# A change to a kernel

A Trainium2 kernel in Tile for eight cores. Each change is traced through the code before it is run; then its result is given, and at the end why.

## The inputs

From the reference program:

~~~python
D_MODEL = 1024
BATCH = 1
SEQ = 256
DEPTH = 1
N_ATTN_HEADS = 8
ATTN_HEAD_DIM = 64
ATTN_WIDTH = N_ATTN_HEADS * ATTN_HEAD_DIM
MOBA_BLOCK = 256
MOBA_TOPK = 3
Q_BLOCK = 128
GMLP_GROUPS = 8
GMLP_GROUP_DIM = 64
GMLP_WIDTH = GMLP_GROUPS * GMLP_GROUP_DIM
GMLP_CHUNK = 128
IN_SPLITS = (ATTN_WIDTH, 2 * ATTN_WIDTH, 3 * ATTN_WIDTH,
             3 * ATTN_WIDTH + GMLP_WIDTH, 3 * ATTN_WIDTH + 2 * GMLP_WIDTH,
             3 * ATTN_WIDTH + 2 * GMLP_WIDTH + D_MODEL)
IN_COLS = 3 * ATTN_WIDTH + 2 * GMLP_WIDTH + 2 * D_MODEL
PEER_HEADS = 8
PEER_N_KEYS = 128
PEER_N_EXPERTS = PEER_N_KEYS * PEER_N_KEYS
PEER_QUERY_DIM = 256
PEER_HALF = PEER_QUERY_DIM // 2
PEER_TOPK = 16
PEER_TOKEN_BLOCK = 128
ALPHA = float((2.0 * DEPTH) ** 0.25)
BETA = float((8.0 * DEPTH) ** -0.25)
LN_EPS = 1e-5
kernel_name = 'moba_gmlp_peer_deepnorm_adaln_block'
_drawn_inputs = setup_float32
def setup_float32(seed: int = 0) -> dict:
    key = jax.random.key(0)
    ks = jax.random.split(key, 24)
    L, D = DEPTH, D_MODEL
    nrm = lambda k, shape, s: jax.random.normal(k, shape, jnp.float32) * s
    return {
        'x': nrm(ks[0], (BATCH, SEQ, D), 1.0),
        'c': nrm(ks[1], (BATCH, D), 1.0),
        'w_cond': nrm(ks[2], (L, D, 6 * D), 0.2 * D ** -0.5),
        'b_cond': nrm(ks[3], (L, 6 * D), 0.01),
        'w_in': nrm(ks[4], (L, D, IN_COLS), D ** -0.5),
        'w_attn_up': nrm(ks[5], (L, ATTN_WIDTH, D), ATTN_WIDTH ** -0.5),
        'w_gmlp_up': nrm(ks[6], (L, GMLP_WIDTH, D), GMLP_WIDTH ** -0.5),
        'w_out': nrm(ks[7], (L, D, D), BETA * D ** -0.5),
        'sgu_ln_g': 1.0 + nrm(ks[8], (L, GMLP_GROUPS, GMLP_GROUP_DIM), 0.02),
        'sgu_ln_b': nrm(ks[9], (L, GMLP_GROUPS, GMLP_GROUP_DIM), 0.02),
        'w_spatial': nrm(ks[10], (L, GMLP_GROUPS, GMLP_CHUNK, GMLP_CHUNK), 0.5 * GMLP_CHUNK ** -0.5),
        'b_spatial': 1.0 + nrm(ks[11], (L, GMLP_GROUPS, GMLP_CHUNK), 0.02),
        'ln1_g': 1.0 + nrm(ks[12], (L, D), 0.02),
        'ln1_b': nrm(ks[13], (L, D), 0.02),
        'w_peer_q': nrm(ks[14], (L, D, PEER_HEADS * PEER_QUERY_DIM), D ** -0.5),
        'peer_sub_keys': nrm(ks[15], (L, PEER_HEADS, 2, PEER_N_KEYS, PEER_HALF), PEER_HALF ** -0.5),
        'peer_u': nrm(ks[16], (L, PEER_N_EXPERTS, D), D ** -0.5),
        'peer_v': nrm(ks[17], (L, PEER_N_EXPERTS, D), BETA),
        'ln2_g': 1.0 + nrm(ks[18], (L, D), 0.02),
        'ln2_b': nrm(ks[19], (L, D), 0.02),
    }
def setup_float32(seed=0):
    import zlib
    import numpy as np
    out = dict(_drawn_inputs(seed))
    spreads = {}
    factors = {'sgu_ln_g': 15.884,
     'sgu_ln_b': 17.181,
     'b_spatial': 3.417,
     'ln2_g': 24.55,
     'ln2_b': 23.992}
    for name, (base, spread) in spreads.items():
        noise = np.random.default_rng([zlib.crc32(name.encode()), seed]).standard_normal(out[name].shape)
        drawn = base * np.exp(spread * noise) if base else spread * noise
        out[name] = __import__('jax').numpy.asarray(drawn.astype(out[name].dtype))
    for name, factor in factors.items():
        out[name] = (out[name] * factor).astype(out[name].dtype)
    return out
def setup_inputs():
    return {k: jnp.asarray(v).astype(jnp.bfloat16) for k, v in setup_float32(0).items()}
~~~

## The kernel

This version passes the check below.

~~~python
import ml_dtypes
import numpy as np
from concourse import mybir, bass
AX = ("core_a", "core_b", "hbm")
RG = [list(range(8))]
BF = mybir.dt.bfloat16
H = mybir.dt.float16
F32 = mybir.dt.float32
I32 = mybir.dt.int32
ALU = mybir.AluOpType
ACT = mybir.ActivationFunctionType
X_AXIS = mybir.AxisListType.X
ALPHA = float(2.0 ** 0.25)
EPS = 1e-5
NC = 60
def input_shard_spec():
    return {
        "c": (None, AX),
        "w_cond": (None, AX, None),
        "w_attn_up": (None, None, AX),
        "w_gmlp_up": (None, None, AX),
        "sgu_ln_g": (None, AX, None),
        "sgu_ln_b": (None, AX, None),
        "w_spatial": (None, AX, None, None),
        "b_spatial": (None, AX, None),
        "w_out": (None, AX, None),
        "w_peer_q": (None, None, AX),
        "peer_sub_keys": (None, AX, None, None, None),
        "peer_u": (None, AX, None),
        "peer_v": (None, AX, None),
    }
def _bias():
    q = np.arange(128)
    bias = np.full((8, 128, 384), -1e30, np.float32)
    for h in range(8):
        sl = 2.0 ** -(h + 1)
        for tile, off, nk in ((0, 0, 128), (1, 128, 256)):
            t = q[:, None] + 128 * tile
            k = np.arange(nk)[None, :]
            bias[h, :, off:off + nk] = np.where(t >= k, -sl * (t - k), -1e30)
    return bias.astype(ml_dtypes.bfloat16)
def _codes():
    code = [b for b in range(16)]
    code += [a * 16 + b for a in (1, 2, 3) for b in range(8)]
    code += [a * 16 + b for a in (4, 5, 6, 7) for b in range(3)]
    code += [a * 16 for a in range(8, 16)]
    assert len(code) == NC
    need = {a * 16 + b for a in range(16) for b in range(16) if (a + 1) * (b + 1) <= 16}
    assert need <= set(code)
    return code
def _consts():
    p = np.arange(128)
    ident = np.eye(128, dtype=np.float32)
    selm = (np.arange(136)[None, :] == 7 + 8 * (p[:, None] % 16)).astype(np.float32)
    qm = np.where(p[:, None] // 8 == p[None, :] // 8, 1.0 / 1024, 0.0).astype(np.float32)
    cd = np.broadcast_to(np.array(_codes(), dtype=np.float32), (128, NC))
    f = np.concatenate([selm, qm, cd], axis=1).astype(ml_dtypes.bfloat16)
    return ident.astype(ml_dtypes.bfloat16), f
def kernel(tc, ins, outs):
    nc = tc.nc
    V, S, G, T, Y = nc.vector, nc.scalar, nc.gpsimd, nc.tensor, nc.sync
    out = outs[0]
    id_np, cf_np = _consts()
    bias_t = nc.inline_tensor(_bias(), name="alibi_bias")
    id_t = nc.inline_tensor(id_np, name="const_id")
    cf_t = nc.inline_tensor(cf_np, name="const_f")
    SYNC = mybir.DependencyInfo(mybir.DependencyClass.Sync, mybir.DependencyReason.DATA)
    def after(inst, other):
        tc.add_manual_dep(inst.ins, other.ins.name, SYNC, reason="issue order of bulk loads")
        return inst
    from contextlib import ExitStack
    with ExitStack() as es:
        P1 = es.enter_context(tc.sbuf_pool(name="persist", bufs=1))
        UR = es.enter_context(tc.sbuf_pool(name="uraw", bufs=7))
        OH = es.enter_context(tc.sbuf_pool(name="oh", bufs=2))
        PSA = es.enter_context(tc.psum_pool(name="psa", bufs=2))
        PSW = es.enter_context(tc.psum_pool(name="psw", bufs=1))
        PSU = es.enter_context(tc.psum_pool(name="psu", bufs=2))
        PSB = es.enter_context(tc.psum_pool(name="psb", bufs=3))
        def sb(name, shape, dt, tag=None):
            return P1.tile(shape, dt, name=name, tag=tag or name)
        def ps(name, shape, dt=F32):
            return PSA.tile(shape, dt, name=name, tag="psa")
        def psu(name, shape, dt=F32):
            return PSU.tile(shape, dt, name=name, tag="psu")
        def psb(name, shape, dt=F32):
            return PSB.tile(shape, dt, name=name, tag="psb")
        modp1 = sb("modp1", [128, 16], F32)
        modp2 = [sb(f"modp2{j}", [128, (8, 24)[j]], F32) for j in range(2)]
        modr1 = sb("modr1", [128, 8, 16], F32)
        modr2 = [sb(f"modr2{j}", [128, 8, (8, 24)[j]], F32) for j in range(2)]
        cat = sb("cat", [128, 256], H)
        catr = sb("catr", [128, 8, 256], H)
        mrg = sb("mrg", [128, 256], H)
        h2 = sb("h2", [128, 8, 32], H)
        h2r = sb("h2r", [128, 8, 8, 32], H)
        info = [sb(f"info{h}", [48, 128], H) for h in range(2)]
        infor = [sb(f"infor{h}", [128, 3, 16], H) for h in range(2)]
        gs = [sb("gs0", [128, 8, 16, 16], H)]
        gr = [sb(f"gr{h}", [128, 8, 16, 16], H) for h in range(2)]
        pp = [sb(f"pp{h}", [128, 1024], H) for h in range(2)]
        pr0 = gr[0][:].rearrange("p s a b -> p (s a b)")[:, 0:1024].rearrange("p (s d) -> p s d", s=8)
        pr1 = [sb(f"pr1{i}", [128, n], H) for i, n in enumerate((512, 384, 128))]
        fin = [sb(f"fin{h}", [128, 128], BF) for h in range(2)]
        finr = [sb(f"finr{h}", [64, 8, 256], BF) for h in range(2)]
        shared = [modr1, catr, h2r] + modr2 + infor + gr + pr1 + finr
        cT = sb("cT", [128, 1], BF)
        S.dma_start(out=cT[:], in_=ins["c"][0].unsqueeze(1))
        x_sb = sb("x_sb", [128, 2, 1024], BF, "xw0")
        xd = ins["x"][0]
        Y.dma_start(out=x_sb[:, 0, :], in_=xd[0:128, :])
        Y.dma_start(out=x_sb[:, 1, :], in_=xd[128:256, :])
        wc = sb("wc", [128, 6144], BF, "big")
        S.dma_start(out=wc[:, 0:2048], in_=ins["w_cond"][0][:, 0:2048])
        identb = sb("identb", [128, 128], BF)
        Y.dma_start(out=identb[:], in_=id_t[:, :])
        vrow = sb("vrow", [16, 128], BF)
        Y.dma_start(out=vrow[:], in_=ins["b_cond"][0][0:2048].rearrange("(a p) -> a p", p=128))
        pid = Y.partition_id()
        wsrc = sb("wsrc", [128, 512], H)
        V.memset(wsrc[:], 0.0)
        onesb = sb("onesb", [1, 64], BF)
        G.memset(onesb[:], 1.0)
        negh = sb("negh", [128, 2], F32)
        G.memset(negh[:], -0.5)
        epst = sb("epst", [128, 1], F32)
        G.memset(epst[:], EPS)
        onesm = sb("onesm", [128, 128], BF)
        G.memset(onesm[:], 1.0 / 1024)
        ones1 = sb("ones1", [128, 128], BF)
        G.memset(ones1[:], 1.0)
        scr = sb("scr", [128, 1], F32)
        def rsqrt(o, v, n):
            V.tensor_scalar(o, v, EPS, None, op0=ALU.add)
            G.tensor_tensor(o, o, negh[:, 0:n], op=ALU.pow)
        cc = es.enter_context(tc.collective(replica_groups=RG, shared_outs=[t[:] for t in shared], sems=24))
        sem = cc.sems
        nx = [0]
        def xchg(dst, src, **kw):
            k = nx[0]
            nx[0] += 1
            inc = cc.remote_dma_broadcast_einops(dst, src, remote_sem=sem[k], **kw)
            cc.wait_inc(sem[k], inc, acquire=[dst])
        es.enter_context(tc.manual_schedule(engines={mybir.EngineType.PE, mybir.EngineType.DVE, mybir.EngineType.Activation, mybir.EngineType.Pool, mybir.EngineType.SP}))
        S.activation(scr[:], epst[:], ACT.Gelu)
        cth = sb("cth", [128, 1], F32)
        S.activation(cth[:], cT[:], ACT.Tanh, scale=0.5)
        cs = sb("cs", [128, 1], H)
        pwm = PSW.tile([128, 512], F32, name="pwm")
        def warm(n):
            for _ in range(n):
                T.matmul(pwm[:], wsrc[:, 0:128], wsrc[:], start=True, stop=True)
        for _ in range(5):
            T.matmul(pwm[:], wsrc[:, 0:128], x_sb[:, 1, 0:512], start=True, stop=True)
        vt_ps = psu("vt_ps", [128, 16], BF)
        T.transpose(vt_ps[:], vrow[:], identb[0:16, 0:16])
        vt8 = sb("vt8", [128, 48], F32)
        vg = sb("vg", [128, 16], F32)
        win = ins["w_in"][0].rearrange("(k p) c -> p k c", p=128)
        wqk = sb("wqk", [128, 8, 128], BF, "wqkd")
        wgu = sb("wgu", [128, 8, 64], BF)
        wvg = sb("wvg", [128, 8, 128], BF, "wvg_sE")
        wga = sb("wga", [128, 8, 128], BF, "wga_gt2r")
        wgg = sb("wgg", [128, 8, 128], BF, "wgg_x1z")
        Y.dma_start(out=wvg[:, :, 0:64], in_=win[:, :, bass.ds(pid * 64 + 1024, 64)])
        Y.dma_start(out=wvg[:, :, 64:128], in_=win[:, :, bass.ds(pid * 64 + 2048, 64)])
        xn = sb("xn", [128, 2, 1024], H, "xw1")
        st = sb("st", [128, 2, 2, 6], F32)
        mv = sb("mv", [128, 2, 2], F32)
        rs = sb("rs", [128, 2], F32)
        def xstats(i):
            for j in range(2):
                V.bn_stats(st[:, i, j, :], x_sb[:, i, 512 * j:512 * j + 512])
        def xaggr(i):
            V.bn_aggr(mv[:, i, :], st[:, i].rearrange("p a b -> p (a b)"))
            rsqrt(rs[:, i:i + 1], mv[:, i, 1:2], 1)
        def xnorm(i):
            V.tensor_scalar(xn[:, i, :], x_sb[:, i, :], mv[:, i, 0:1], rs[:, i:i + 1], op0=ALU.subtract, op1=ALU.mult)
        identh = sb("identh", [128, 128], H)
        xstats(0)
        nb = sb("nb", [128, 1], F32)
        V.scalar_tensor_tensor(cs[:], cth[:], 1.0, cT[:], op0=ALU.add, op1=ALU.mult)
        xaggr(0)
        G.tensor_scalar(nb[:], mv[:, 0, 0:1], rs[:, 0:1], -1.0, op0=ALU.mult, op1=ALU.mult)
        S.activation(xn[:, 0, :], x_sb[:, 0, :], ACT.Identity, scale=rs[:, 0:1], bias=nb[:])
        xstats(1)
        V.bn_aggr(mv[:, 1, :], st[:, 1].rearrange("p a b -> p (a b)"))
        V.tensor_scalar(vt8[:, 0:16], vt_ps[:], 0.125, None, op0=ALU.mult)
        rsqrt(rs[:, 1:2], mv[:, 1, 1:2], 1)
        V.tensor_scalar(vt8[:, 8:16], vt8[:, 8:16], 0.125, None, op0=ALU.add)
        pm1 = psu("pm1", [128, 16])
        for j in range(16):
            pm1_mm = T.matmul(pm1[:, j:j + 1], wc[:, 128 * j:128 * j + 128], cs[:], start=True, stop=True)
        warm(1)
        mp1 = V.scalar_tensor_tensor(modp1[:], pm1[:], 0.5, vt8[:, 0:16], op0=ALU.mult, op1=ALU.add)
        xchg(modr1[:], modp1[:], repeat="R p f -> S p R f")
        V.tensor_copy(identh[:], identb[:])
        xnorm(1)
        Y.dma_start(out=wqk[:, :, 0:64], in_=win[:, :, bass.ds(pid * 64, 64)])
        after(Y.dma_start(out=wqk[:, :, 64:128], in_=win[:, :, bass.ds(pid * 64 + 512, 64)]), mp1)
        wsp = sb("wsp", [128, 128], BF)
        Y.dma_start(out=wsp[:], in_=ins["w_spatial"][0, 0])
        bias = sb("bias", [128, 384], BF)
        Y.dma_start(out=bias[:], in_=bias_t[bass.ds(pid, 1), :, :].rearrange("a p f -> p (a f)"))
        bsp = sb("bsp", [1, 128], BF)
        sgb = sb("sgb", [128, 2, 64], BF)
        Y.dma_start(out=bsp[:], in_=ins["b_spatial"][0])
        Y.dma_start(out=wgu[:], in_=win[:, :, bass.ds(pid * 64 + 1536, 64)])
        Y.dma_start(out=wga[:], in_=win[:, :, bass.ds(pid * 128 + 2560, 128)])
        Y.dma_start(out=sgb[:, 0, :], in_=ins["sgu_ln_g"][0].broadcast_to([128, 64]))
        Y.dma_start(out=sgb[:, 1, :], in_=ins["sgu_ln_b"][0].broadcast_to([128, 64]))
        Y.dma_start(out=wgg[:], in_=win[:, :, bass.ds(pid * 128 + 3584, 128)])
        def load_wc(j):
            return Y.dma_start(out=wc[:, 2048 + 1024 * j:3072 + 1024 * j], in_=ins["w_cond"][0][:, 2048 + 1024 * j:3072 + 1024 * j])
        load_wc(0)
        wup = sb("wup", [128, 8, 128], BF, "wup_s2")
        Y.dma_start(out=wup[0:64], in_=ins["w_attn_up"][0].rearrange("(r p) c -> p r c", p=64))
        Y.dma_start(out=wup[64:128], in_=ins["w_gmlp_up"][0].rearrange("(r p) c -> p r c", p=64))
        xo = sb("xo", [32, 1024], BF)
        Y.dma_start(out=xo[:], in_=xd[bass.ds(pid * 32, 32), :])
        vraw = sb("vraw", [128, 6, 8], BF)
        Y.dma_start(out=vraw[:, 0:4, :], in_=ins["b_cond"][0][2048:6144].rearrange("(m p k) -> p m k", m=4, k=8))
        Y.dma_start(out=vraw[:, 4, :], in_=ins["ln1_g"][0].rearrange("(p k) -> p k", k=8))
        Y.dma_start(out=vraw[:, 5, :], in_=ins["ln1_b"][0].rearrange("(p k) -> p k", k=8))
        xb = [psb("xt0", [128, 2, 256], H), psb("xt1", [128, 2, 256], H), psu("xt2", [128, 2, 256], H), psu("xt3", [128, 1, 256], H), psb("xt4", [128, 1, 256], H)]
        xt = [xb[k // 2][:, k % 2] for k in range(6)] + [xb[3][:, 0], xb[4][:, 0]]
        for i in range(2):
            for k in range(8):
                T.transpose(xt[k][:, 128 * i:128 * i + 128], xn[:, i, 128 * k:128 * k + 128], identh[:])
        wspm = sb("wspm", [128, 128], BF)
        G.affine_select(wspm[:], wsp[:], pattern=[[-1, 128]], compare_op=ALU.is_ge, fill=0.0, base=0, channel_multiplier=1)
        ms1 = sb("ms1", [128, 16], F32)
        V.tensor_reduce(ms1[:], modr1[:].rearrange("p r c -> p c r"), axis=X_AXIS, op=ALU.add)
        hT = sb("hT", [128, 8, 256], H, "hTgs")
        for k in range(8):
            if k in (0, 1, 4, 5, 6):
                V.tensor_scalar(hT[:, k, :], xt[k], ms1[:, 8 + k:9 + k], ms1[:, k:k + 1], op0=ALU.mult, op1=ALU.add)
            else:
                S.activation(hT[:, k, :], xt[k], ACT.Identity, bias=ms1[:, k:k + 1], scale=ms1[:, 8 + k:9 + k])
        pvg = ps("pvg", [128, 2, 128])
        pqk = ps("pqk", [128, 256])
        KO = (0, 2, 1, 3, 4, 5, 6, 7)
        for n, k in enumerate(KO):
            for i in range(2):
                T.matmul(pvg[:, i, :], hT[:, k, 128 * i:128 * i + 128], wvg[:, k, :], start=(n == 0 and i == 0), stop=(n == 7), skip_group_check=True)
        for n, k in enumerate(KO):
            T.matmul(pqk[:], wqk[:, k, :], hT[:, k, :], start=(n == 0), stop=(n == 7))
        def zmm(po, w, ks=range(8)):
            for k in ks:
                T.matmul(po, w[:, k, :], hT[:, k, :], start=(k == 0), stop=(k == 7))
        pS = [psb(f"pS{i}", [128, 256]) for i in range(2)]
        QT = ((0, 128), (128, 256))
        for i, (o, n) in enumerate(QT):
            T.matmul(pS[i][:, 0:n], identb[:], bias[:, o:o + n], start=True, stop=False)
        pwt = psu("pwt", [128, 128], BF)
        T.transpose(pwt[:], wspm[:], identb[:])
        pgu = psu("pgu", [128, 256])
        zmm(pgu[64:128, :], wgu, range(3))
        gv = sb("gv", [128, 2, 64], F32)
        S.activation(gv[:], pvg[:, :, 64:128], ACT.Gelu)
        S.activation(scr[:], epst[:], ACT.Exp)
        st2 = sb("st2", [128, 2, 6], F32)
        mv2 = sb("mv2", [128, 2, 2], F32)
        rs2 = sb("rs2", [128, 2], F32)
        vv = sb("vv", [128, 2, 64], H)
        vvb = sb("vvb", [128, 2, 64], H)
        for i in range(2):
            V.bn_stats(st2[:, i, :], gv[:, i, :])
        qT = sb("qT", [64, 256], H)
        kT = sb("kT", [64, 256], H)
        vsb = sb("vsb", [128, 2, 64], H)
        wspT = sb("wspT", [128, 128], BF)
        V.tensor_scalar(qT[:], pqk[0:64, :], 0.125, None, op0=ALU.mult)
        V.tensor_copy(kT[:], pqk[64:128, :])
        V.tensor_copy(vsb[:], pvg[:, :, 0:64])
        V.tensor_copy(wspT[:], pwt[:])
        for i in range(2):
            V.bn_aggr(mv2[:, i, :], st2[:, i, :])
        rsqrt(rs2[:], mv2[:, :, 1], 2)
        for i, (o, n) in enumerate(QT):
            T.matmul(pS[i][:, 0:n], qT[:, 128 * i:128 * i + 128], kT[:, 0:n], start=False, stop=True)
        zmm(pgu[64:128, :], wgu, range(3, 8))
        pr_ = sb("pr_", [128, 384], F32)
        prb = sb("prb", [128, 384], H)
        mx = sb("mx", [128, 2], F32)
        sm = sb("sm", [128, 2], F32)
        ptp = [psb(f"ptp{i}", [128, n // 128, 128], H) for i, (o, n) in enumerate(QT)]
        ptb = sb("ptb", [128, 3, 128], H)
        for i, (o, n) in enumerate(QT):
            V.tensor_reduce(mx[:, i:i + 1], pS[i][:, 0:n], axis=X_AXIS, op=ALU.max, negate=True)
            S.activation(pr_[:, o:o + n], pS[i][:, 0:n], ACT.Exp, bias=mx[:, i:i + 1], accum_out=sm[:, i:i + 1])
        S.activation(scr[:], epst[:], ACT.Gelu)
        guT = sb("guT", [128, 256], F32)
        S.activation(guT[64:128, :], pgu[64:128, :], ACT.Gelu)
        def soft(i):
            o, n = QT[i]
            V.reciprocal(sm[:, i:i + 1], sm[:, i:i + 1])
            V.tensor_scalar(prb[:, o:o + n], pr_[:, o:o + n], sm[:, i:i + 1], None, op0=ALU.mult)
            for b in range(n // 128):
                j = o // 128 + b
                T.transpose(ptp[i][:, b, :], prb[:, 128 * j:128 * j + 128], identh[:])
        sg = sb("sg", [128, 2, 256], H)
        pgate = ps("pgate", [128, 256])
        def vvn(i):
            V.tensor_scalar(vv[:, i, :], gv[:, i, :], mv2[:, i, 0:1], rs2[:, i:i + 1], op0=ALU.subtract, op1=ALU.mult)
        psv = psu("psv", [128, 256])
        for i in range(2):
            T.matmul(psv[64:128, 128 * i:128 * i + 128], onesb[:], bsp[:], start=(i == 0), stop=False, skip_group_check=True)
        zmm(pgate[:], wga, range(3))
        soft(0)
        vvn(0)
        vvn(1)
        zmm(pgate[:], wga, range(3, 8))
        soft(1)
        pgate2 = psb("pgate2", [128, 256])
        V.tensor_tensor(vv[:], vv[:], sgb[:, 0:1, :].broadcast_to([128, 2, 64]), op=ALU.mult)
        V.tensor_copy(ptb[:, 0:1], ptp[0][:])
        V.tensor_tensor(vvb[:], vv[:], sgb[:, 1:2, :].broadcast_to([128, 2, 64]), op=ALU.add)
        V.tensor_copy(ptb[:, 1:3], ptp[1][:])
        for i in range(2):
            T.matmul(psv[64:128, 128 * i:128 * i + 128], vvb[:, i, :], wspT[:], start=False, stop=(i == 1), skip_group_check=True)
        pat = ps("pat", [64, 256])
        T.matmul(pat[:, 0:128], vsb[:, 0, :], ptb[:, 0, :], start=True, stop=True)
        T.matmul(pat[:, 128:256], vsb[:, 0, :], ptb[:, 1, :], start=True, stop=False)
        T.matmul(pat[:, 128:256], vsb[:, 1, :], ptb[:, 2, :], start=False, stop=True)
        V.tensor_tensor(cat[64:128, :], psv[64:128, :], guT[64:128, :], op=ALU.mult)
        xchg(catr[64:128], cat[64:128, :], repeat="R p f -> S p R f")
        cat_s = S.copy(cat[0:64, :], pat[:])
        xchg(catr[0:64], cat[0:64, :], repeat="R p f -> S p R f")
        wout = sb("wout", [128, 1024], BF, "wv")
        after(Y.dma_start(out=wout[:], in_=ins["w_out"][0]), cat_s)
        urs = {}
        VT = ((0,), (5,), (6,), (7,), (11,), (12, 13), (14, 15))
        vset = sum(VT, ())
        u_gate = [None]
        def u_dma(**kw):
            r = Y.dma_start(**kw)
            if u_gate[0] is not None:
                after(r, u_gate[0])
            return r
        def u_load(il):
            g0 = [g for g in VT if il in g]
            n = len(g0[0]) if g0 else 1
            t = UR.tile([128, 1024], BF, name="ur", tag="ur") if n == 1 else sb("ur2", [128, 1024 * n], BF, {12: "xw1", 14: "xw0"}[il])
            if not g0:
                urs[il] = t[:]
                return Y.dma_start(out=t[:], in_=ins["peer_u"][0][128 * il:128 * il + 128, :])
            for i in range(n):
                urs[il + i] = t[:, 1024 * i:1024 * i + 1024]
            for a in range(4):
                r = u_dma(out=t[32 * a:32 * a + 32].rearrange("p (g d) -> p g d", d=256),
                                in_=ins["peer_u"][0][128 * il:128 * il + 128 * n, 256 * a:256 * a + 256].rearrange("(g j) d -> j g d", j=32))
            return r
        def u_vt(il):
            V.transpose(uT[:, il].rearrange("p k e -> p (k e)").bitcast(F32).rearrange("p (b g j) -> p b g j", b=4, g=4),
                        urs[il].bitcast(F32).rearrange("p (g i b) -> p b g i", g=4, b=4))
        def u_st(il, k):
            if il not in vset:
                return uT[:, il, k, :]
            return uT[:, il].rearrange("p k e -> p (k e)").rearrange("p (b e two) -> p b e two", b=4, two=2)[:, k // 2, :, k % 2]
        vm = vt8[:, 16:48]
        G.tensor_scalar(vm, vraw[:, 0:4, :].rearrange("p m k -> p (m k)"), 0.125, None, op0=ALU.mult)
        for lo in (0, 16):
            G.tensor_scalar(vm[:, lo:lo + (16 if lo else 8)], vm[:, lo:lo + (16 if lo else 8)], 0.125, None, op0=ALU.add)
        G.tensor_copy(vg[:], vraw[:, 4:6, :].rearrange("p m k -> p (m k)"))
        zmm(pgate2[:], wgg)
        S.activation(sg[:, 0, :], pgate[:], ACT.Tanh, scale=0.5)
        S.activation(sg[:, 1, :], pgate2[:], ACT.Tanh, scale=0.5)
        mods = sb("mods", [128, 32], F32)
        def mod_send(g):
            lo, hi = ((0, 8), (8, 32))[g]
            pm2 = (psb if g else ps)("pm2", [128, hi - lo])
            for j in range(lo, hi):
                T.matmul(pm2[:, j - lo:j - lo + 1], wc[:, 1024 * (2 + j // 8) + j % 8:1024 * (3 + j // 8):8], cs[:], start=True, stop=True)
            r = V.scalar_tensor_tensor(modp2[g][:], pm2[:], 0.5, vt8[:, 16 + lo:16 + hi], op0=ALU.mult, op1=ALU.add)
            xchg(modr2[g][:], modp2[g][:], repeat="R p f -> S p R f")
            return r
        def mod_recv(g):
            lo, hi = ((0, 8), (8, 32))[g]
            V.tensor_reduce(mods[:, lo:hi], modr2[g][:].rearrange("p r c -> p c r"), axis=X_AXIS, op=ALU.add)
        after(load_wc(1), mod_send(0))
        load_wc(2)
        load_wc(3)
        u_load(0)
        def mat(nm, col):
            m = sb(nm, [128, 8, 32], H)
            G.tensor_copy(m[:], col.unsqueeze(2).broadcast_to([128, 8, 32]))
            return m
        g1m = mat("g1m", vg[:, 0:8])
        b1m = mat("b1m", vg[:, 8:16])
        x1z = sb("x1z", [128, 8, 2, 16, 4], H, "wgg_x1z")
        G.memset(x1z[:], 0.0)
        id32 = sb("id32", [128, 64], H)
        G.tensor_tensor(id32[:], identh[:, 0:64], identh[:, 64:128], op=ALU.add)
        G.tensor_tensor(id32[:, 0:32], id32[:, 0:32], id32[:, 32:64], op=ALU.add)
        nmask = sb("nmask", [128, 2, 128], I32)
        G.iota(nmask[:], pattern=[[0, 2], [1, 128]], base=0, channel_multiplier=0)
        aidx = sb("aidx", [128, 16, 16], H)
        G.iota(aidx[:], pattern=[[1, 16], [0, 16]], base=0, channel_multiplier=0, allow_small_or_imprecise_dtypes=True)
        iotax = sb("iotax", [128, 128, 8], H)
        G.iota(iotax[:], pattern=[[1, 128], [0, 8]], base=0, channel_multiplier=0, allow_small_or_imprecise_dtypes=True)
        pxo = psu("pxo", [128, 8, 32], BF)
        for k in range(8):
            T.transpose(pxo[:, k, :], xo[:, k::8], identb[0:32, 0:32])
        xoT = sb("xoT", [128, 8, 32], H)
        S.activation(xoT[:], pxo[:], ACT.Copy, scale=ALPHA)
        S.preload_act_table_set("natural_log_exp_and_others")
        pG = psb("pG", [128, 256])
        pA = psb("pA", [128, 256])
        for r in range(8):
            T.matmul(pG[:], wup[64:128, r, :], catr[64:128, r, :], start=(r == 0), stop=(r == 7))
        for r in range(8):
            T.matmul(pA[:], wup[0:64, r, :], catr[0:64, r, :], start=(r == 0), stop=(r == 7))
        warm(2)
        m1 = sb("m1", [128, 256], H)
        m2 = sb("m2", [128, 256], H)
        V.scalar_tensor_tensor(m2[:], sg[:, 1, :], 1.0, pG[:], op0=ALU.add, op1=ALU.mult)
        V.scalar_tensor_tensor(m1[:], sg[:, 0, :], 1.0, pA[:], op0=ALU.add, op1=ALU.mult)
        V.tensor_tensor(mrg[:], m1[:], m2[:], op=ALU.add)
        mod_recv(0)
        gt1h = sb("gt1h", [128, 8], F32)
        V.tensor_scalar(gt1h[:], mods[:, 0:8], 0.5, None, op0=ALU.mult)
        po = gs[0][:].rearrange("p s a b -> p s (a b)").rearrange("p s (k t) -> p s k t", k=8)
        por = gr[1][:].rearrange("p s a b -> p s (a b)").rearrange("p s (k t) -> p s k t", k=8)
        for q in range(4):
            pop = (psb if q % 2 == 0 else ps)("pop", [128, 2, 256])
            for j in range(2):
                T.matmul(pop[:, j, :], wout[:, 2 * q + j::8], mrg[:], start=True, stop=True)
            for j in range(2):
                k = 2 * q + j
                o, i = po[:, :, k, :], pop[:, j, :].rearrange("p (s t) -> p s t", s=8)
                if q % 2 == 0:
                    V.tensor_scalar(o, i, gt1h[:, k:k + 1], None, op0=ALU.mult)
                else:
                    S.activation(o, i, ACT.Copy, scale=gt1h[:, k:k + 1])
            if q % 2:
                xchg(por[:, :, 2 * q - 2:2 * q + 2, :], po[:, :, 2 * q - 2:2 * q + 2, :], rearrange="R p S k t -> S p R k t")
        mp_op = mod_send(1)
        after(u_load(1), mp_op)
        u_load(2)
        u_load(3)
        u_load(4)
        wq = sb("wq", [128, 8, 256], BF)
        uT = sb("uT", [128, 16, 8, 128], BF)
        pts = {}
        def u_tr(il):
            pts[il] = psu("upt", [128, 8, 128], BF)
            for k in range(8):
                T.transpose(pts[il][:, k, :], urs[il][:, k::8], identb[:])
        def u_ev(il, E):
            if E == "V":
                V.tensor_copy(uT[:, il], pts[il][:])
            else:
                S.copy(uT[:, il], pts[il][:])
        u_vt(0)
        warm(1)
        pO = [psb(f"pO{g}", [128, 4, 32]) for g in range(2)]
        for g in range(2):
            T.matmul(pO[g][:], identh[:], xoT[:, 4 * g:4 * g + 4, :], start=True, stop=False)
            for r in range(8):
                T.matmul(pO[g][:], identh[:], por[:, r, 4 * g:4 * g + 4, :], start=False, stop=(r == 7))
        def bc(v, n=8):
            return v.unsqueeze(2).broadcast_to([128, n, 32])
        def bcm(v):
            return v.unsqueeze(1).broadcast_to([128, 8, 32])
        def ln_T(nm, y, o, g, b, parts, after_mm):
            sq = sb(nm + "_sq", [128, 8, 32], BF)
            pst = ps(nm + "_st", [128, 32])
            pse = ps(nm + "_se", [128, 32])
            for lo, hi in parts(sq):
                for k in range(lo, hi):
                    T.matmul(pst[:], onesm[:], y[:, k, :], start=(k == 0), stop=(k == 7))
                for k in range(lo, hi):
                    T.matmul(pse[:], onesm[:], sq[:, k, :], start=(k == 0), stop=(k == 7))
            after_mm()
            mu2 = sb(nm + "_mu2", [128, 32], F32)
            muh = sb(nm + "_muh", [128, 32], H)
            va = sb(nm + "_va", [128, 32], F32)
            rd = sb(nm + "_rd", [128, 32], H)
            t = sb(nm + "_t", [128, 8, 32], H)
            hv = (slice(0, 4), slice(4, 8))
            S.activation(mu2[:], pst[:], ACT.Square)
            V.tensor_tensor(va[:], pse[:], mu2[:], op=ALU.subtract)
            S.activation(va[:], va[:], ACT.Ln, bias=epst[:])
            S.activation(rd[:], va[:], ACT.Exp, scale=-0.5)
            V.tensor_copy(muh[:], pst[:])
            for s_ in hv:
                V.tensor_tensor(t[:, s_], y[:, s_], bcm(muh[:])[:, s_], op=ALU.subtract)
            for s_ in hv:
                V.tensor_tensor(t[:, s_], t[:, s_], g[:, s_], op=ALU.mult)
            for s_ in hv:
                V.tensor_tensor(t[:, s_], t[:, s_], bcm(rd[:])[:, s_], op=ALU.mult)
            return [V.tensor_tensor(o[:, s_], t[:, s_], b[:, s_], op=ALU.add) for s_ in hv]
        yy = sb("yy", [128, 8, 32], H)
        def y1_parts(sq):
            for g in range(2):
                sl = slice(4 * g, 4 * g + 4)
                (S.copy if g else V.tensor_copy)(yy[:, sl], pO[g][:])
                S.activation(sq[:, sl], pO[g][:], ACT.Square)
                yield 4 * g, 4 * g + 4
        def y2_parts(sq):
            for g in range(2):
                sl = slice(4 * g, 4 * g + 4)
                V.tensor_tensor(sq[:, sl], yy[:, sl], yy[:, sl], op=ALU.mult)
                yield 4 * g, 4 * g + 4
        def mid1():
            u_tr(1)
            u_tr(2)
            warm(1)
        sc2m, sh2m = sb("sc2m", [128, 8, 32], H), sb("sh2m", [128, 8, 32], H)
        gt2c = sb("gt2c", [128, 8], H)
        ln_T("l1", yy[:], yy[:], g1m[:], b1m[:], y1_parts, mid1)
        Y.dma_start(out=wq[:], in_=ins["w_peer_q"][0].rearrange("(p k) c -> p k c", k=8))
        keys = sb("keys", [128, 2, 128], BF)
        Y.dma_start(out=keys[:], in_=ins["peer_sub_keys"][0, 0].rearrange("c n h -> n c h"))
        u_load(5)
        u_ev(1, "S")
        gt2r = sb("gt2r", [128, 2, 512], H, "wga_gt2r")
        def mid2():
            mod_recv(1)
            G.tensor_copy(gt2c[:], mods[:, 24:32])
            G.tensor_copy(sc2m[:], mods[:, 16:24].unsqueeze(2).broadcast_to([128, 8, 32]))
            G.tensor_copy(sh2m[:], mods[:, 8:16].unsqueeze(2).broadcast_to([128, 8, 32]))
            for c in range(4):
                G.tensor_copy(x1z[32 * c:32 * c + 32, :, :, :, c], yy[32 * c:32 * c + 32].rearrange("p k (h t) -> p k h t", h=2))
            u_tr(3)
            for d in range(2):
                for k in range(8):
                    T.matmul(pgt[d][:, k::8], gt2c[:, k:k + 1].broadcast_to([128, 128]), identh[:, 64 * d:64 * d + 64], start=True, stop=True)
        pgt = [psb(f"pgt{d}", [128, 512]) for d in range(2)]
        h2_op = ln_T("l2", yy[:], h2[:], sc2m[:], sh2m[:], y2_parts, mid2)
        for g in range(2):
            xchg(h2r[:, :, 4 * g:4 * g + 4, :], h2[:, 4 * g:4 * g + 4, :], repeat="R p k t -> S p R k t")
        u_ev(2, "S")
        u_ev(3, "S")
        u_tr(4)
        u_ev(4, "S")
        S.activation(scr[:], epst[:], ACT.Gelu)
        pkt = ps("pkt", [128, 2, 128], BF)
        for c in range(2):
            T.transpose(pkt[:, c, :], keys[:, c, :], identb[:])
        warm(4)
        kyT = sb("kyT", [128, 2, 128], BF)
        V.tensor_copy(kyT[:], pkt[:])
        u_vt(5)
        u_gate[0] = h2_op[1]
        u_load(6)
        u_gate[0] = None
        u_load(7)
        cf = sb("cf", [128, 264 + NC], BF)
        Y.dma_start(out=cf[:], in_=cf_t[:, :])
        for il in (8, 9, 10, 11, 12):
            u_load(il)
        g2b2 = sb("g2b2", [128, 2, 128], BF)
        for j, nm in enumerate(("ln2_g", "ln2_b")):
            Y.dma_start(out=g2b2[:, j, :], in_=ins[nm][0].rearrange("(c d) -> c d", c=8).unsqueeze(0).broadcast_to([16, 8, 128]))
        u_load(14)
        vw = sb("vw", [128, 16, 1024], BF, "wv")
        vq = [(d, q) for d in range(2) for q in range(4)]
        def v_load(n, gate=None):
            for _ in range(n):
                d, q = vq.pop(0)
                x = Y.dma_start(out=vw[:, 4 * q:4 * q + 4, 512 * d:512 * d + 512],
                                in_=ins["peer_v"][0][512 * q:512 * q + 512, 512 * d:512 * d + 512].rearrange("(a p) d -> p a d", p=128))
                if gate is not None:
                    after(x, gate)
                    gate = None
        v_load(2)
        cdi = sb("cdi", [128, 2, NC], I32)
        G.tensor_copy(cdi[:], cf[:, 264:264 + NC].unsqueeze(1).broadcast_to([128, 2, NC]))
        selm = cf[:, 0:136]
        qm = sb("qm", [128, 128], F32)
        G.tensor_copy(qm[:], cf[:, 136:264])
        h2v = h2r[:].rearrange("p r k (h t) -> p k h r t", h=2)
        pqT = sb("pqT", [128, 2, 256], H)
        ga = sb("ga", [128, 16, 256], H, "big")
        def aT(il, mid=None):
            pa = psb("pa", [128, 256])
            for k in range(8):
                if k == 4 and mid:
                    mid()
                T.matmul(pa[:], u_st(il, k), h2v[:, k], start=(k == 0), stop=(k == 7))
            S.activation(ga[:, il, :], pa[:], ACT.Gelu)
        pq = [ps(f"pq{c}", [128, 256]) for c in range(2)]
        for ks, c in ((range(4), 0), (range(4), 1), (range(4, 8), 0), (range(4, 8), 1)):
                for k in ks:
                    T.matmul(pq[c][:], wq[:, k, 128 * c:128 * c + 128], h2v[:, k], start=(k == 0), stop=(k == 7))
        S.copy(pqT[:, 0, :], pq[0][:])
        S.copy(pqT[:, 1, :], pq[1][:])
        u_vt(6)
        for d in range(2):
            S.copy(gt2r[:, d, :], pgt[d][:])
        sE = sb("sE", [128, 2, 2, 128], F32, "wvg_sE")
        s2 = sb("s2", [128, 2, 2, 128], F32, "wup_s2")
        top = sb("top", [128, 2, 2, 16], F32)
        def scores():
            for i in range(2):
                pss = ps("pss", [128, 2, 128])
                for c in range(2):
                    T.matmul(pss[:, c, :], pqT[:, c, 128 * i:128 * i + 128], kyT[:, c, :], start=True, stop=True)
                if i == 0:
                    u_vt(7)
                V.scalar_tensor_tensor(sE[:, i].rearrange("p a b -> p (a b)").bitcast(I32), pss[:].rearrange("p a b -> p (a b)").bitcast(I32),
                                       -128, nmask[:].rearrange("p a b -> p (a b)"), op0=ALU.bitwise_and, op1=ALU.bitwise_or)
        def ut(il):
            u_tr(il)
            u_ev(il, "S")
        aT(0, scores)
        pxr = psu("pxr", [128, 256])
        for k in range(8):
            T.matmul(pxr[:, k::8], x1z[:, k].rearrange("p h t c -> p (h t c)"), id32[:, 0:32], start=True, stop=True)
        x1row = sb("x1row", [128, 256], H)
        x1w = S.activation(x1row[:], pxr[:], ACT.Copy, scale=ALPHA)
        x1r = [sb(f"x1r{h}", [128, 128], H) for h in range(2)]
        for h in range(2):
            Y.dma_start(out=x1r[h][:], in_=x1row[64 * h:64 * h + 64, :].rearrange("q (e d) -> q e d", e=2))
        aT(1)
        aT(2)
        aT(3)
        def onehot(h, t8, mid=None):
            oa = OH.tile([128, 128, 8], H, name="oa", tag="oa")
            ob = OH.tile([128, 128, 8], H, name="ob", tag="ob")
            def col(x):
                return infor[h][:, x, 8 * t8:8 * t8 + 8].unsqueeze(1).broadcast_to([128, 128, 8])
            V.tensor_tensor(oa[:], iotax[:], col(0), op=ALU.is_equal)
            if mid:
                mid()
            V.tensor_tensor(ob[:], iotax[:], col(1), op=ALU.is_equal)
            if t8 == 0:
                G.tensor_tensor(oa[:], oa[:], col(2), op=ALU.mult)
            else:
                V.tensor_tensor(oa[:], oa[:], col(2), op=ALU.mult)
            return oa, ob
        IC = [(i, c) for i in range(2) for c in range(2)]
        for i, c in IC:
            V.max(top[:, i, c, 0:8], sE[:, i, c, :])
        for i, c in IC:
            V.match_replace(s2[:, i, c, :], top[:, i, c, 0:8], sE[:, i, c, :], -3e38)
        for i, c in IC:
            V.max(top[:, i, c, 8:16], s2[:, i, c, :])
        idi = sb("idi", [128, 2, 2, 16], I32)
        V.tensor_scalar(idi[:], top[:].bitcast(I32), 127, None, op0=ALU.bitwise_and)
        idx = [sb(f"idx{i}", [128, 2, 16, 16], H) for i in range(2)]
        for i in range(2):
            G.tensor_copy(idx[i][:], idi[:, i].unsqueeze(3).broadcast_to([128, 2, 16, 16]))
        cand = sb("cand", [128, 2, NC], F32)
        def pair(o, a0, na, nb):
            V.tensor_tensor(cand[:, :, o:o + na * nb].rearrange("p i (a b) -> p i a b", a=na),
                            top[:, :, 0, a0:a0 + na].unsqueeze(3).broadcast_to([128, 2, na, nb]),
                            top[:, :, 1, 0:nb].unsqueeze(2).broadcast_to([128, 2, na, nb]), op=ALU.add)
        pair(0, 0, 1, 16)
        pair(16, 1, 3, 8)
        pair(40, 4, 4, 3)
        pair(52, 8, 8, 1)
        candf = cand[:].rearrange("p a b -> p (a b)").bitcast(I32)
        V.scalar_tensor_tensor(candf, candf, -256, cdi[:].rearrange("p a b -> p (a b)"), op0=ALU.bitwise_and, op1=ALU.bitwise_or)
        best = sb("best", [128, 2, 16], F32)
        c2 = sb("c2", [128, 2, NC], F32)
        for i in range(2):
            V.max(best[:, i, 0:8], cand[:, i, :])
        for i in range(2):
            V.match_replace(c2[:, i], best[:, i, 0:8], cand[:, i, :], -3e38)
        for i in range(2):
            V.max(best[:, i, 8:16], c2[:, i])
        dx = sb("dx", [128, 2, 16], F32)
        ge = sb("ge", [128, 2, 16], F32)
        zs = sb("zs", [128, 2], F32)
        V.tensor_tensor(dx[:], best[:], best[:, :, 0:1].broadcast_to([128, 2, 16]), op=ALU.subtract)
        S.activation(dx[:], dx[:], ACT.Tanh, scale=-0.5)
        abi = sb("abi", [128, 2, 2, 16], I32)
        V.tensor_scalar(abi[:, :, 1], best[:].bitcast(I32), 15, None, op0=ALU.bitwise_and)
        V.tensor_scalar(abi[:, :, 0], best[:].bitcast(I32), 4, 15, op0=ALU.logical_shift_right, op1=ALU.bitwise_and)
        abb = sb("abb", [128, 2, 2, 16], H)
        V.tensor_copy(abb[:], abi[:])
        inft = sb("inft", [128, 2, 3, 16], H)
        eq = [sb(f"eq{i}", [128, 2, 16, 16], H) for i in range(2)]
        def lookup(i):
            V.tensor_tensor(eq[i][:], abb[:, i].unsqueeze(2).broadcast_to([128, 2, 16, 16]), aidx[:].unsqueeze(1).broadcast_to([128, 2, 16, 16]), op=ALU.is_equal)
            yield
            V.tensor_tensor(eq[i][:], eq[i][:], idx[i][:], op=ALU.mult)
            yield
            V.tensor_tensor(eq[i][:, :, 0:8], eq[i][:, :, 0:8], eq[i][:, :, 8:16], op=ALU.add)
            yield
            V.tensor_tensor(eq[i][:, :, 0:4], eq[i][:, :, 0:4], eq[i][:, :, 4:8], op=ALU.add)
            yield
            V.tensor_tensor(eq[i][:, :, 0:2], eq[i][:, :, 0:2], eq[i][:, :, 2:4], op=ALU.add)
            yield
            V.tensor_tensor(inft[:, i, 0:2], eq[i][:, :, 0], eq[i][:, :, 1], op=ALU.add)
        def weights():
            V.tensor_scalar(ge[:], dx[:], 1.0, None, op0=ALU.add)
            yield
            V.reciprocal(ge[:], ge[:])
            yield
            V.tensor_scalar(ge[:], ge[:], 2.0, -1.0, op0=ALU.mult, op1=ALU.add)
            yield
            V.tensor_reduce(zs[:], ge[:], axis=X_AXIS, op=ALU.add)
            yield
            V.reciprocal(zs[:], zs[:])
            yield
            V.tensor_tensor(inft[:, :, 2, :], ge[:], zs[:].unsqueeze(2).broadcast_to([128, 2, 16]), op=ALU.mult)
        def weave(*gens):
            gens = list(gens)
            while gens:
                for g in list(gens):
                    try:
                        next(g)
                    except StopIteration:
                        gens.remove(g)
        def send_info(i):
            pin = ps("pin", [48, 128], H)
            T.transpose(pin[:], inft[:, i].rearrange("p a b -> p (a b)"), identh[:])
            r = V.tensor_copy(info[i][:], pin[:])
            xchg(infor[i][:], info[i][:], rearrange="R (x k) (S t) -> S (R k) x t", sizes={"x": 3, "k": 16})
            return r
        ut(8)
        aT(4)
        aT(5)
        ut(9)
        ut(10)
        aT(6)
        weave(lookup(0), weights())
        u_vt(11)
        info_op = [send_info(0)]
        v_load(1, info_op[0])
        weave(lookup(1))
        aT(7)
        aT(8)
        o0 = [onehot(0, 0, lambda: info_op.append(send_info(1)))]
        v_load(2, info_op[1])
        aT(9)
        aT(10)
        aT(11)
        gs_op = [None]
        def gmat(h, t8, o, ev="SS"):
            oa, ob = o
            for b in range(2):
                pg = (psu if b else ps)("pg", [128, 4, 128])
                for q in range(4):
                    T.matmul(pg[:, q, :], ob[:, :, 4 * b + q], oa[:, :, 4 * b + q], start=True, stop=True)
                t0 = 8 * t8 + 4 * b
                gs_op[0] = (S.copy if ev[b] == "S" else V.tensor_copy)(gs[h][:, :, :, t0:t0 + 4].rearrange("p s i t -> p (s i) t"), pg[:].rearrange("p t i -> p i t"))
        gav = ga[:].rearrange("p i (h r t) -> p i h r t", h=2, r=8)
        W = [sb(f"W{h}", [128, 16, 8, 16], H, f"xw{h}") for h in range(2)]
        def wmul(h, i4s=range(4)):
            for i4 in i4s:
                V.tensor_tensor(W[h][:, 4 * i4:4 * i4 + 4], gav[:, 4 * i4:4 * i4 + 4, h], gr[h][:, :, 4 * i4:4 * i4 + 4, :].rearrange("p r i t -> p i r t"), op=ALU.mult)
        gs.append(sb("gs1", [128, 8, 16, 16], H, "hTgs"))
        o0.append(onehot(0, 1))
        u_vt(12)
        u_vt(13)
        gmat(0, 1, o0[1])
        gmat(0, 0, o0[0], "VS")
        xchg(gr[0][:], gs[0][:], rearrange="R p S i t -> S p R i t")
        v_load(3, gs_op[0])
        u_vt(14)
        u_vt(15)
        for il in range(12, 15):
            aT(il)
        o1 = [onehot(1, 0)]
        wmul(0, range(3))
        aT(15)
        wmul(0, [3])
        o1.append(onehot(1, 1))
        S.preload_act_table_set("natural_log_exp_and_others")
        def v_mm(h, lo, n, mid=None, at=12):
            pv = psb("pv", [128, n])
            for il in range(16):
                if mid and il == at:
                    mid()
                T.matmul(pv[:], W[h][:, il].rearrange("p r t -> p (r t)"), vw[:, il, lo:lo + n], start=(il == 0), stop=(il == 15))
            return pv
        def v_out(h, lo, n, pv, dst=None):
            V.tensor_tensor(pp[h][:, lo:lo + n], pv[:], gt2r[:].rearrange("p d o -> p (d o)")[:, lo:lo + n], op=ALU.mult)
            if dst is not None:
                xchg(dst[:], pp[h][:, lo:lo + n], rearrange="R (S t) d -> S (R t) d")
        epsr = sb("epsr", [1, 130], F32)
        G.memset(epsr[:], EPS)
        G.memset(epsr[:, 128:129], 0.0)
        G.memset(epsr[:, 129:130], 1.0)
        ov = out[0].flatten().rearrange("(r h q d) -> h q r d", r=8, h=2, q=64)
        class Finish:
            def __init__(self, h):
                self.h = h
                self.mv = sb(f"mv3{h}", [128, 2], F32)
                if h == 0:
                    y = sb("y0", [128, 128], F32)
                    V.tensor_reduce(y[:], pr0.rearrange("q r d -> q d r"), axis=X_AXIS, op=ALU.add)
                    V.tensor_tensor(y[:], y[:], x1r[0][:], op=ALU.add)
                    self.tiles = [y, y]
                    return
                self.tiles = [psu("pf", [128, 128]), psb("pf2", [128, 128])]
                for o in self.tiles:
                    T.matmul(o[:], identh[:], x1r[1][:], start=True, stop=False)
            def sel(self, c, src):
                for o in self.tiles:
                    T.matmul(o[:], selm[:, 7 - c:135 - c], src, start=False, stop=(c == 7))
            def stats(self):
                h = self.h
                junk = sb(f"junk{h}", [128, 128], BF)
                S.activation(junk[:], self.tiles[1][:], ACT.Square, accum_out=self.mv[:, 1:2])
                V.tensor_reduce(self.mv[:, 0:1], self.tiles[0][:], axis=X_AXIS, op=ALU.add)
            def mm(self):
                self.pms = ps("pms", [128, 2])
                T.matmul(self.pms[:], epsr[:, 0:128], epsr[:, 128:130], start=True, stop=False)
                T.matmul(self.pms[:], qm[:], self.mv[:], start=False, stop=True)
            def end(self):
                h, pf, pms = self.h, self.tiles[0], self.pms
                msq = sb(f"msq{h}", [128, 1], F32)
                nv = sb(f"nv{h}", [128, 1], F32)
                mt = sb(f"mt{h}", [128, 2], F32)
                V.tensor_copy(mt[:], pms[:])
                S.activation(msq[:], mt[:, 0:1], ACT.Square)
                S.activation(nv[:], msq[:], ACT.Ln, bias=mt[:, 1:2], scale=-1.0)
                S.activation(nv[:], nv[:], ACT.Exp, scale=-0.5)
                yn = sb(f"yn{h}", [128, 128], F32)
                V.scalar_tensor_tensor(yn[:], pf[:], mt[:, 0:1], g2b2[:, 0, :], op0=ALU.subtract, op1=ALU.mult)
                V.scalar_tensor_tensor(fin[h][:], yn[:], nv[:], g2b2[:, 1, :], op0=ALU.mult, op1=ALU.add)
                for q in self.parts():
                    xchg(finr[h][q].rearrange("q r (e d) -> q r e d", e=2), fin[h][2 * q.start:2 * q.stop], repeat="R (q e) d -> S q R e d", sizes={"e": 2})
            def parts(self):
                return [slice(0, 32), slice(32, 64)] if self.h else [slice(0, 64)]
            def store(self):
                h = self.h
                for q, E in zip(self.parts(), (Y, S)):
                    E.dma_start(out=ov[h][q], in_=finr[h][q])
        def gmat1():
            gmat(1, 0, o1[0])
            gmat(1, 1, o1[1])
            xchg(gr[1][:], gs[1][:], rearrange="R p S i t -> S p R i t")
        v_out(0, 0, 512, v_mm(0, 0, 512, gmat1))
        wmul(1)
        v_out(0, 512, 512, v_mm(0, 512, 512))
        xchg(pr0[:], pp[0][:], rearrange="R (S t) (c d) -> S (t c) R d", sizes={"c": 8})
        f0 = Finish(0)
        f0.stats()
        v_out(1, 0, 512, v_mm(1, 0, 512), pr1[0])
        p = v_mm(1, 512, 384, f0.mm, 8)
        f0.end()
        v_out(1, 512, 384, p, pr1[1])
        p = v_mm(1, 896, 128)
        f1 = Finish(1)
        for c in range(4):
            f1.sel(c, pr1[0][:, 128 * c:128 * c + 128])
        for c in range(3):
            f1.sel(4 + c, pr1[1][:, 128 * c:128 * c + 128])
        v_out(1, 896, 128, p, pr1[2])
        f0.store()
        f1.sel(7, pr1[2][:])
        f1.stats()
        f1.mm()
        f1.end()
        f1.store()
~~~

## The check

Each version is built for the chip and then run in the instruction-level simulator with its race detector on. The run must end, and the outputs must be finite and agree with the reference within bounds. A version can fail by a data race, a semaphore race, a deadlock, NaN or inf, wrong values, a read of memory that it has not written, or a refusal by the build. The simulator fills memory that was never written with NaN and refuses most reads of bytes that still belong to an earlier tile. Tile gives a tile its slot at its first write; tiles of one tag take their slots in the order in which the code first writes them, while other ready work may be reordered; a deadlock over slots is found when the kernel is built. The race detector takes semaphore waits and drains, with what follows from them, as order. Queue order serves between TensorE's matmuls and transposes, except in the row-tile case below; on another engine it does not order a compute instruction's write after an earlier compute instruction's read, whatever the distance. It also counts as data races, when nothing orders them, two engines on one PSUM bank and 32-partition quadrant, reads included; two matmuls from different row tiles of one tiling mode into one bank and quadrant; and two Pool instructions in which different Q7 cores both read or both write the same 16 partitions, the cores being counted from each operand's start partition. A wait on an engine's compute instruction covers its earlier compute instructions. Most reads of SBUF or PSUM bytes last written under another tensor's name are refused, padding included.

## Change 1, to the kernel above

~~~diff
--- before.py
+++ after.py
@@ -539,7 +539,7 @@
         pkt = ps("pkt", [128, 2, 128], BF)
         for c in range(2):
             T.transpose(pkt[:, c, :], keys[:, c, :], identb[:])
-        warm(4)
+        warm(1)
         kyT = sb("kyT", [128, 2, 128], BF)
         V.tensor_copy(kyT[:], pkt[:])
         u_vt(5)
@@ -598,8 +598,6 @@
                 pss = ps("pss", [128, 2, 128])
                 for c in range(2):
                     T.matmul(pss[:, c, :], pqT[:, c, 128 * i:128 * i + 128], kyT[:, c, :], start=True, stop=True)
-                if i == 0:
-                    u_vt(7)
                 V.scalar_tensor_tensor(sE[:, i].rearrange("p a b -> p (a b)").bitcast(I32), pss[:].rearrange("p a b -> p (a b)").bitcast(I32),
                                        -128, nmask[:].rearrange("p a b -> p (a b)"), op0=ALU.bitwise_and, op1=ALU.bitwise_or)
         def ut(il):
@@ -719,7 +717,7 @@
         ut(10)
         aT(6)
         weave(lookup(0), weights())
-        u_vt(11)
+        u_vt(7)
         info_op = [send_info(0)]
         v_load(1, info_op[0])
         weave(lookup(1))
@@ -745,6 +743,7 @@
             for i4 in i4s:
                 V.tensor_tensor(W[h][:, 4 * i4:4 * i4 + 4], gav[:, 4 * i4:4 * i4 + 4, h], gr[h][:, :, 4 * i4:4 * i4 + 4, :].rearrange("p r i t -> p i r t"), op=ALU.mult)
         gs.append(sb("gs1", [128, 8, 16, 16], H, "hTgs"))
+        u_vt(11)
         o0.append(onehot(0, 1))
         u_vt(12)
         u_vt(13)
~~~

### Trace

1. The hunks, in order.
   - `warm(4)` becomes `warm(1)`: three fewer matmuls into `pwm` (pool PSW, its own bank), reading `wsrc`.
   - In `scores()`, `if i == 0: u_vt(7)` goes: a VectorE transpose from `urs[7]` (tag "ur", bufs 7) to `uT[:, 7]`.
   - After `weave(lookup(0), weights())`, `u_vt(11)` becomes `u_vt(7)`.
   - After `gs.append(...)`, `u_vt(11)` is added, before `onehot(0, 1)`.

2. Hunk 1. `pwm` is read nowhere; each warm matmul has `start=True, stop=True`. Its neighbours on TensorE are the `pkt` transposes and the `pq` matmuls. `V.tensor_copy(kyT[:], pkt[:])` depends on `pkt`, not on `pwm`. No wait of another engine hangs on the removed matmuls, so only time changes.

3. Readers of `uT[:, 7]`. `u_st(7, k)` is read in `aT(7)`, which stands after `weave(lookup(1))`. The new `u_vt(7)` stands before `send_info(0)`, hence before `aT(7)` in program order. The write is traced before the read, so the dependency is recorded as read after write.

4. Readers of `uT[:, 11]`. `aT(11)` stands after `v_load(2, info_op[1])`: the sequence is `aT(9)`, `aT(10)`, `aT(11)`, then `gs_op`, `gmat` and `wmul` definitions, then `gs.append`, then the new `u_vt(11)`. So `aT(11)` now comes before the write of `uT[:, 11]`.

5. Does anything else write `uT[:, 11]`? The writers are `u_ev(il, ...)` for 1, 2, 3, 4 and, through `ut`, 8, 9, 10; and `u_vt` for 0, 5, 6, 7, 11, 12, 13, 14, 15. `VT` names `(11,)` as a vector-transposed group, and only `u_vt(11)` fills it. `uT` is one tile `[128, 16, 8, 128]`, tag "uT", bufs 1, with no memset. Slice 11 is at byte 11 * 2048 = 22528 to 24575 of each partition, disjoint from the other slices.

6. Could Tile move the write ahead of the read? `tc.manual_schedule` lists PE, DVE, Activation, Pool and SP, so the written order governs within each of these engines, though not between TensorE's read and VectorE's write. Beyond that, dependencies come from the access history in trace order: the matmuls of `aT(11)` read first, and the later transpose is a write after read. The write would wait for the matmuls, not the reverse. So `aT(11)` reads 128 partitions of `uT[:, 11]` that nothing has written.

7. Is the slot of `uT` reserved by then? Its first write is `u_vt(0)`, so the tile exists; slice 11 is unwritten. The simulator fills never-written memory with NaN. Might these bytes hold another tile's data? "uT" is a tag of its own with one slot, so no earlier tile of that tag lived there.

8. Does a deadlock at build come first? Slots of "ur": single loads in order are 0, 1, 2, 3, 4, 5, 6, 7, 8, 9, 10, 11, with 12 and 14 in "xw1" and "xw0". Slots: 7 takes slot 0 (released by `u_vt(0)`), 8 takes slot 1 from tile 1, 9 slot 2, 10 slot 3, 11 slot 4. Tile 7 has index 7 and tile 11 index 11; no later tile of the tag waits on either. The delayed `u_vt(7)` and `u_vt(11)` therefore block no load. `v_load` loads go to "vw", tag "wv", last held by `wout`, unaffected.

9. Does moving `u_vt(7)` stall something in a cycle? `aT(4)`, `aT(5)`, `aT(6)` read slices 4, 5 and 6, written by `u_ev(4)`, `u_vt(5)`, `u_vt(6)` earlier. VectorE order: lookups, `u_vt(7)`, `send_info(0)`, whose copy waits for the `pin` transpose. TensorE meets that transpose after `aT(6)` and needs only `inft`. No cycle. The same count of exchanges runs in the same order, so semaphore numbers are unchanged.

10. Does the new `u_vt(11)` have legal operands? It is the same instruction as before, at `urs[11]` to `uT[:, 11]`. Its neighbours are `oa`/`ob` products and `u_vt(12)`; nothing there conflicts. Writing after the `aT(11)` reads, it waits for TensorE.

11. What would `aT(11)` do if the read passed? `pa` would be NaN, then `ga[:, 11, :]`, `W`, `pv` and the outputs. Which report is first: the matmul's operand read precedes any NaN in a result, so a read of unwritten memory is met at its source.

12. Weighing: hunks 1 and 2 and the move of slice 7 hold. The move of slice 11 puts its sole write after its sole reader, on every schedule, since the recorded order is the written one. The forecast is failure by a read of memory never written; NaN is the alternative label if the simulator lets the read through.

Verdict before the run: it reads memory that it has not written, or goes out of bounds (chance of passing: 2 in 100).

### Result

The version read memory that it had not written, or went out of bounds.

~~~text
concourse.bass_interp.WorkerFailure: Worker process crashed during simulation: 1 (exit code 1), 2 (exit code 1), 3 (exit code 1), 4 (exit code 1), 5 (exit code 1), 6 (exit code 1), 7 (exit code 1), 8 (exit code 1)
Worker 1 raised RuntimeError: Attempt to read data for sbuf tensor uT_567 (id: 106) accessed memory that's uninitialized
(The other workers' errors are in this exception's `raised`, and on stderr.)
~~~

## Trying a fix

Steps 4 to 6 found it: `uT_567` in the message is the tile `uT`, whose slice 11 `aT(11)` reads before the moved `u_vt(11)`. A repair must put writer before reader; moving `aT(11)` into the later loop keeps the transpose where the change wants it.

~~~diff
--- before.py
+++ after.py
@@ -728,5 +728,4 @@
         aT(9)
         aT(10)
-        aT(11)
         gs_op = [None]
         def gmat(h, t8, o, ev="SS"):
@@ -754,5 +753,5 @@
         u_vt(14)
         u_vt(15)
-        for il in range(12, 15):
+        for il in range(11, 15):
             aT(il)
         o1 = [onehot(1, 0)]
~~~

Slice 11 is now written before `aT(11)` reads it, and `wmul(0, range(3))`, the first reader of `ga[:, 11]`, still follows. No other "psb" tile lies between the old and new places, so its slot order stays. The new risk is a queue cycle through `gmat` and the exchange of `gr[0]`, but neither needs `ga[:, 11]`. A hidden race is the smaller remaining risk. Chance of passing: 91 in 100.

The patched version passed the check.

The pass confirms that `aT(11)`, placed first in the loop with 12 to 14, reads a slice already written; the patched version was not run on a chip. It cures the fault and keeps every line of change 1. It gives up the work of `aT(11)` ahead of the `gmat` calls of half 0. By the code, `u_vt(11)` before `aT(9)` would also put the write ahead of the read. The two hunks were tested only together.

## Why change 1 failed

A dependency runs from a write that stands earlier in the trace, and a read with none finds whatever the bytes hold; the code and the message bear this out. Before the change `u_vt(11)` stood ahead of `send_info(0)`, so the slice was filled first. A chip would be harmed too, by the code alone: the matmul would multiply stale SBUF bytes into `ga[:, 11, :]` and so into the outputs (not run).

The trace in hindsight. The forecast was right, and steps 4 to 6 decided it.

The slot count in step 8 holds: seven slots take tiles 0 to 6, so 7 takes slot 0, and 8 to 11 take slots 1 to 4. The patched version leaves these loads and both delayed transposes where change 1 put them, and it builds and passes.

The result settles the doubt left in step 12: the simulator refuses the read itself, before any NaN can reach an output.

To carry over. When a change moves the call that fills one slice of a shared tile, find every reader of that slice and check that the call still stands before the first of them, here `u_vt(il)` before `aT(il)`.
